# A change to a kernel

A Trainium2 kernel in Tile. Each change is traced through the code before it is run; then its result is given, and at the end why.

## The inputs

From the reference program:

~~~python
D_MODEL = 1024
BATCH = 1
SEQ = 256
DEPTH = 2
GRID_W = 64
CTX_LEN = 256
MIX_WIDTH = D_MODEL
N_BRANCH = 3
HEAD_DIM = 128
ATT_HEADS = MIX_WIDTH // HEAD_DIM
ATT_KV_HEADS = ATT_HEADS // 4
ATT_WIDTH = ATT_HEADS * HEAD_DIM
KV_WIDTH = ATT_KV_HEADS * HEAD_DIM
Q_BLOCK = 128
ROPE_THETA = 10000.0
HG_KDIM = 128
HG_HEADS = MIX_WIDTH // HG_KDIM
HG_VDIM = MIX_WIDTH // HG_HEADS
HG_KWIDTH = HG_HEADS * HG_KDIM
HG_VWIDTH = HG_HEADS * HG_VDIM
HG_CHUNK = 64
HG_MIN_F = 1e-6
HY_WIDTH = MIX_WIDTH
HY_ORDER = 2
HY_SHORT = 3
HY_BANDS = 16
HY_EMB = 1 + 2 * HY_BANDS
HY_FILTER_HIDDEN = 64
HY_FAST_DECAY = 0.3
HY_SLOW_DECAY = 1.5
HY_TARGET = 1e-2
HY_MIN_DECAY = math.log(HY_TARGET) / HY_SLOW_DECAY
HY_MAX_DECAY = math.log(HY_TARGET) / HY_FAST_DECAY
D_FF = 4 * D_MODEL
EPS = 1e-6
F32 = jnp.float32
IN_TOTAL = (ATT_WIDTH + 2 * KV_WIDTH + 3 * HG_KWIDTH + 2 * HG_VWIDTH
            + (HY_ORDER + 1) * HY_WIDTH + N_BRANCH * D_MODEL)
_first_inputs = setup_inputs
~~~

The reference program's inputs, by name, type and shape:

~~~text
x: float32 [1, 256, 1024]
c: float32 [1, 1024]
ctx: float32 [1, 256, 1024]
c_ctx: float32 [1024]
ada_w: float32 [2, 1024, 6144]
ada_b: float32 [2, 6144]
norm1_g: float32 [2, 1024]
norm2_g: float32 [2, 1024]
w_in: float32 [2, 1024, 12800]
q_norm_g: float32 [2, 128]
k_norm_g: float32 [2, 128]
hg_lb_raw: float32 [2, 2, 1024]
hg_norm_g: float32 [2, 128]
hy_short_w: float32 [2, 3, 3072]
hy_short_b: float32 [2, 3072]
hy_filt_w1: float32 [2, 33, 64]
hy_filt_b1: float32 [2, 64]
hy_filt_w2: float32 [2, 64, 64]
hy_filt_b2: float32 [2, 64]
hy_filt_w3: float32 [2, 64, 4096]
hy_freq: float32 [2, 2, 64]
hy_bias: float32 [2, 2, 1024]
w_branch: float32 [2, 3, 1024, 1024]
w_out: float32 [2, 1024, 1024]
w_mlp1: float32 [2, 1024, 4096]
w_mlp2: float32 [2, 4096, 1024]
~~~

## The kernel

This version passes the check below. Parts that the changes do not touch are left out, as marked.

~~~python
import heapq
import math
import re
from contextlib import ExitStack, contextmanager
from itertools import chain
from types import SimpleNamespace
import numpy as np
import concourse.bass as bass
import concourse.tile as tile
from concourse import mybir
from concourse.masks import make_identity
F32 = mybir.dt.float32
F32R = mybir.dt.float32r
U8 = mybir.dt.uint8
AF = mybir.ActivationFunctionType
ALU = mybir.AluOpType
AX = mybir.AxisListType
P = 128
D = 1024
KT = D // P
NL = 256
NC = 256
NT = NL + NC
DEPTH = 2
HEADS = 8
EPS = 1e-6
MIN_F = 1e-6
ATT_SCALE = P ** -0.5
C_Q, C_K, C_V = 0, 1024, 1280
C_HQ, C_HF, C_HB, C_HI, C_HG = 1536, 2560, 3584, 4608, 5632
C_HY = 6656
C_GT = 9728
PAR = {}
_off = 0
for _n, _w in (("n1g", 16), ("n2g", 16), ("qg", 2), ("kg", 2), ("lbraw", 32), ("hgn", 2),
               ("sw", 2 * 72), ("sb", 2 * 24), ("hb", 2 * 16), ("adab", 96)):
    PAR[_n] = (_off, _w)
    _off += _w
NPAR = _off
RING = 66
WBUF = 4
LOOK = 4
FIRST = 9
AHEAD = 2
MARGIN = 16
WINDOW = 400
GATE = 8
CAPS = {"ring": RING, "raw": WBUF, "whi": WBUF, "wlo": WBUF, "small": 32, "psum": 8}
class VT:
    __slots__ = ("name", "shape", "dt", "pool", "real", "slot", "left", "writer", "readers", "end", "live", "n")
    def __init__(self, name, shape, dt, pool):
        self.name, self.shape, self.dt, self.pool = name, tuple(shape), dt, pool
        self.real = self.slot = None
        self.left = 0
        self.writer, self.readers = None, []
        self.end = 0.0
        self.live = False
class View:
    __slots__ = ("vt", "path", "shape")
    def __init__(self, vt, path=(), shape=None):
        self.vt, self.path, self.shape = vt, path, tuple(shape if shape is not None else vt.shape)
    def __getitem__(self, idx):
        ix = idx if isinstance(idx, tuple) else (idx,)
        shp = []
        for i, n in enumerate(self.shape):
            if i >= len(ix):
                shp.append(n)
            elif isinstance(ix[i], slice):
                shp.append(len(range(*ix[i].indices(n))))
        return View(self.vt, self.path + (("getitem", idx),), shp)
    def rearrange(self, pat, **kw):
        l, r = (x.strip() for x in pat.split("->"))
        tok = lambda x: [g.strip("()").split() for g in re.findall(r"\([^)]*\)|\S+", x)]
        size = dict(kw)
        for g, n in zip(tok(l), self.shape):
            known = [size[a] for a in g if a in size]
            for a in g:
                if a not in size:
                    size[a] = n // int(np.prod(known)) if known else n
        return View(self.vt, self.path + (("rearrange", (pat, kw)),), [int(np.prod([size[a] for a in g])) for g in tok(r)])
    def unsqueeze(self, d):
        shp = list(self.shape)
        shp.insert(d, 1)
        return View(self.vt, self.path + (("unsqueeze", d),), shp)
    def to_broadcast(self, shape):
        return View(self.vt, self.path + (("to_broadcast", shape),), shape)
    def ap(self):
        a = self.vt.real
        for m, x in self.path:
            if m == "getitem":
                a = a[x]
            elif m == "rearrange":
                a = a.rearrange(x[0], **x[1])
            else:
                a = getattr(a, m)(x)
        return a
    def free(self):
        return int(np.prod(self.shape[1:]))
class Op:
    __slots__ = ("eng", "calls", "cost", "prio", "succ", "ndep", "ready", "allocs", "uses", "start", "fin", "seq", "lat")
ENGS = ("tensor", "vector", "scalar", "gpsimd", "sync")
PSUM_CAP = {"pd": 3, "pm": 6}
HELD_CAP = {"att": 2, "adaps": 1, "po": 2, "fsum": 1, "ss": 1}
class Plan:
    def __init__(self, tc):
        self.tc, self.nc = tc, tc.nc
        self.ops = []
        self.prio = 0.0
        self.dprio = None
        self.act_after = None
        self.gate = None
        self.wip = None
        self.group = None
        self.engines = {e: EngProxy(self, e) for e in ENGS}
    def cost(self, eng, m, outs, ins, kw):
        n = max([v.free() for v in outs] or [1])
        if eng == "tensor":
            o = outs[0]
            if m == "transpose":
                return 108.0
            if o.shape[0] <= 32:
                return n / 2.4
            f32r = ins[0].vt.dt == F32R
            return max(n, 128) / 2.4 + 1.0 if f32r else 4 * max(n, 64) / 2.4 + 4.0
        if eng == "vector":
# ... lines 126 to 134 left out
        if m == "dma_start":
            return 465.0 if eng == "sync" else 100.0
        if eng == "scalar":
            if m == "preload_act_table_set":
                return 1300.0
            x = sum(93 for k in ("scale", "bias", "accum_out") if isinstance(kw.get(k), View))
            return 93 + 0.84 * n + x
        if eng == "gpsimd":
            return 80 + (1.0 if m == "memset" else 2.33) * n
        return 465.0
    def record(self, eng, calls):
# ... lines 146 to 148 left out
        op.seq = len(self.ops)
        op.prio = self.prio if self.dprio is None or eng != "sync" else self.dprio
        op.lat = 0.0
        deps = set()
        seen = {}
        for m, a, kw in calls:
            outs, ins = [], []
            for k, v in list(enumerate(a)) + list(kw.items()):
                if isinstance(v, View):
                    (outs if k in ("out", "accum_out", "ap", 0) else ins).append(v)
            op.cost += self.cost(eng, m, outs, ins, kw)
            if eng == "sync" or m == "dma_start":
                sz = max((v.free() * v.shape[0] * 4 for v in outs + ins), default=0)
                op.lat = sz / 330.0
# ... lines 163 to 182 left out
        if eng == "scalar" and self.act_after is not None:
            deps.add(self.act_after)
        if self.gate is not None and (eng == "sync" or op.allocs):
            deps.add(self.gate)
        if self.wip is not None and op.allocs:
# ... lines 188 to 195 left out
    def schedule(self, caps, margin, window):
        SEM = 200.0
        lat = {(a, b): 140.0 for a in ENGS for b in ENGS}
        for e in ENGS:
            lat["tensor", e], lat[e, "tensor"], lat[e, "gpsimd"], lat["gpsimd", e] = 210.0, 280.0, 200.0, 140.0
        wait = {e: [] for e in ENGS}
        rdy = {e: [] for e in ENGS}
# ... lines 203 to 218 left out
        def can(o, t):
            far = rank[o] - front > window
            for vt in o.allocs:
# ... lines 222 to 234 left out
                if not av:
                    return None
                if far and key == "ring" and len(av) <= margin:
                    return None
                t = max(t, av[0][0])
# ... lines 240 to 328 left out
    def issue(self, order, alloc):
        for o in order:
            for vt in o.allocs:
                if vt.real is None:
                    alloc(vt)
            eng = getattr(self.nc, o.eng)
            for m, a, kw in o.calls:
                res = lambda v: v.ap() if isinstance(v, View) else v
                getattr(eng, m)(*[res(v) for v in a], **{k: res(v) for k, v in kw.items()})
class EngProxy:
    def __init__(self, plan, eng):
        self.plan, self.eng = plan, eng
    def __getattr__(self, m):
        def call(*a, **kw):
            p = self.plan
            if p.group is not None:
                p.group.append((m, a, kw))
                return None
            return p.record(self.eng, [(m, a, kw)])
        return call
class Job:
    def __init__(self, src, rhs, n, evac, kind="fm", pre=None, fill=1.0):
        self.src, self.rhs, self.n, self.evac = src, rhs, n, evac
        self.kind, self.pre, self.fill = kind, pre, fill
        self.raw = self.hi = self.lo = None
class Kern:
    def __init__(self, tc, ins, out, es, dbg=None):
        self.tc, self.ins, self.out = tc, ins, out
# ... lines 357 to 364 left out
        mk = lambda name, **kw: es.enter_context(tc.tile_pool(name=name, bufs=1, **kw))
# ... lines 366 to 369 left out
    def nm(self, s):
        self.uid += 1
        return f"{s}_{self.uid}"
    def alloc(self, vt):
        if vt.pool in ("pd", "pm"):
            vt.real = self.psum.tile(list(vt.shape), vt.dt, tag=f"bank{vt.slot}", name=vt.name)
        else:
            vt.real = self.slots.tile(list(vt.shape), vt.dt, tag=f"{vt.pool}{vt.slot}", name=vt.name)
    def V(self, shape, s, dt, pool):
        return View(VT(self.nm(s), shape, dt, pool))
    def T(self, s="t", dt=F32):
        return self.V([P, 512], s, dt, "ring")
    def R(self, s="r"):
        return self.T(s, F32R)
    def PM(self, s="pm"):
        return self.V([P, 512], s, F32, "pm")
    def PD(self, s="pd"):
        return self.V([P, 512], s, F32, "pd")
    def S(self, shape, s="s", dt=F32):
        return self.V(shape, s, dt, "small")
    def fixed(self, real, shape, name, dt):
        vt = VT(name, shape, dt, "const")
        vt.real = real
        return View(vt)
    def C(self, shape, name, dt=F32):
        return self.fixed(self.cpool.tile(shape, dt, tag=name, name=name), shape, name, dt)
    def DR(self, shape, name):
        return self.fixed(self.dpool.tile(shape, F32, name=name), shape, name, F32)
    def mm3(self, ps, w, x, start, stop, skip=False):
        kw = {"skip_group_check": True} if skip else {}
        mm = self.nc.tensor.matmul
        outer, self.plan.group = self.plan.group, []
        mm(ps, lhsT=w[0], rhs=x[0], start=start, stop=False, **kw)
        mm(ps, lhsT=w[0], rhs=x[1], start=False, stop=False, **kw)
        mm(ps, lhsT=w[1], rhs=x[0], start=False, stop=stop, **kw)
        g, self.plan.group = self.plan.group, outer
        if outer is not None:
            outer += g
            return None
        return self.plan.record("tensor", g)
    @contextmanager
    def together(self):
        self.plan.group = []
        yield
        g, self.plan.group = self.plan.group, None
        self.plan.record("tensor", g)
    def mmt(self, ps, x, w, start, stop):
        mm = self.nc.tensor.matmul
        self.plan.group = []
        mm(ps, lhsT=x[0], rhs=w[0], start=start, stop=False, skip_group_check=True)
        mm(ps, lhsT=x[1], rhs=w[0], start=False, stop=False, skip_group_check=True)
        mm(ps, lhsT=x[0], rhs=w[1], start=False, stop=stop, skip_group_check=True)
        g, self.plan.group = self.plan.group, None
        return self.plan.record("tensor", g)
    def split(self, src, hi, lo, pool_lo=False, vec_hi=False):
        if vec_hi:
            self.nc.vector.tensor_copy(hi, src)
        else:
            self.nc.scalar.copy(hi, src)
        (self.nc.gpsimd if pool_lo else self.nc.vector).tensor_tensor(out=lo, in0=src, in1=hi, op=ALU.subtract)
    def load_const(self, name, shape, split=False, q=None):
        q = q or self.nc.sync
        ap = self.ins[name]
        if not split:
# ... lines 434 to 444 left out
    def dump(self, name, ap):
        if name in self.dbg:
            self.nc.sync.dma_start(out=self.dbg[name], in_=ap)
    def spawn(self, gen, line=None, depth=2):
        self.plan.prio = self.cur * 1000.0 + 500.0
        hist = self.lines.setdefault(line, [])
        if line and len(hist) >= depth:
            self.plan.wip = hist[-depth]
        for _ in gen:
            pass
        self.plan.wip = None
        hist.append(self.plan.ops[-1])
    def fill(self, gen, j0, j1, steps):
        self.fillers.append([gen, j0, j1, steps, 0])
    def run_fillers(self, i):
        self.plan.prio = i * 1000.0 + 700.0
        for f in list(self.fillers):
            gen, j0, j1, steps, did = f
            want = steps * (i - j0 + 1) / (j1 - j0) if i < j1 else 1e9
            while f[4] < want:
                f[4] += 1
                try:
                    next(gen)
                except StopIteration:
                    self.fillers.remove(f)
                    break
    def run_jobs(self):
        heads = []
        for i, j in enumerate(self.jobs):
            self.cur = i
            if i >= 3:
                self.plan.gate = heads[i - 3]
            if j.pre:
                self.plan.prio = (i - 2) * 1000.0
                j.pre()
            self.plan.prio = (i - LOOK) * 1000.0
            gate = self.plan.gate
            self.plan.gate = heads[max(0, i - GATE)] if heads else None
            raw, hi, lo = (self.V([P, 1024], n, dt, n) for n, dt in (("raw", F32), ("whi", F32R), ("wlo", F32R)))
            self.nc.sync.dma_start(out=raw, in_=j.src)
            self.split(raw, hi, lo)
            self.plan.gate = gate
            rhs = j.rhs()
            self.plan.prio = i * 1000.0
            head = None
            if j.kind == "fm":
                ps = self.PD()
                w = [t.rearrange("p (k c) -> p k c", k=8) for t in (hi, lo)]
                for k in range(8):
                    o = self.mm3(ps[:, :j.n], [t[:, k, :] for t in w], [t[:, :j.n] for t in rhs[k]], k == 0, k == 7)
                    head = head or o
                res = ps[:, :j.n]
            else:
                half, acc = j.half, j.acc
                if half == 0:
                    acc["ps"] = [self.PD("pdt") for _ in range(j.n // 256)]
                w = [t.rearrange("p (k c) -> p k c", k=4) for t in (hi, lo)]
                for b, ps in enumerate(acc["ps"]):
                    for c in range(2):
                        tk = slice((2 * b + c) * P, (2 * b + c + 1) * P)
                        for k in range(4):
                            xh, xl = rhs[half * 4 + k]
                            o = self.mmt(ps[:, c * 256:(c + 1) * 256], (xh[:, tk], xl[:, tk]), [t[:, k, :] for t in w],
                                         half == 0 and k == 0 and c == 0, half == 1 and k == 3 and c == 1)
                            head = head or o
                res = acc["ps"] if half == 1 else None
            heads.append(head)
            if res is not None:
                self.plan.prio = (i - 3) * 1000.0
                j.evac(res)
            self.run_fillers(i)
        self.plan.gate = None
    def tm_jobs(self, srcs, rhs, n, evac, **kw):
        acc = {}
        for h in range(2):
            j = Job(srcs[h], rhs, n, evac, kind="tm", **kw)
            j.half, j.acc = h, acc
            self.jobs.append(j)
    def fm(self, src, rhs, n, evac, **kw):
        self.jobs.append(Job(src, rhs, n, evac, **kw))
    def setup(self):
        nc, ins = self.nc, self.ins
        self.ident = self.C([P, P], "ident")
        make_identity(self.rnc, self.ident.vt.real)
        self.ones = self.C([P, P], "ones")
        nc.vector.memset(self.ones, 1.0 / 128.0)
        self.ones1 = self.C([P, 1], "ones1")
        nc.vector.memset(self.ones1, 1.0)
        self.eps = self.C([P, 1], "epsc")
        nc.vector.memset(self.eps, EPS)
        self.par = self.load_const("par", [P, NPAR])
    def late_consts(self):
        nc, ins = self.nc, self.ins
        self.rot = self.load_const("rot", [P, P])
        self.cos = self.load_const("ropec", [P, NL])
        self.sin = self.load_const("ropes", [P, NL])
        self.rmask = self.C([P, 512], "rmask")
        nc.vector.memset(self.rmask, 1.0)
        nc.vector.memset(self.rmask.rearrange("p (c t) -> p c t", t=P)[:, :, 0:1], 0.0)
        self.masks = self.C([P, 6, P], "masks", U8)
        for i in range(2):
            t = self.T("mskf")
            nc.sync.dma_start(out=t[:, :3 * P], in_=ins["masks"][:, i * 3 * P:(i + 1) * 3 * P])
            nc.vector.tensor_copy(self.masks[:, i * 3:(i + 1) * 3, :], t[:, :3 * P].rearrange("p (m x) -> p m x", m=3))
    def pv(self, name, i, w=1):
        o, tot = PAR[name]
        return self.par[:, o + i:o + i + w]
    def ada_prep(self):
        nc = self.nc
        cv = self.C([P, 16], "cv")
        nc.sync.dma_start(out=cv, in_=self.ins["cvec"])
        sg = self.S([P, 16], "csg")
        self.early = [nc.scalar.activation(out=sg, in_=cv, func=AF.Sigmoid)]
        self.cs = self.C([P, 8, 32], "cs")
        nc.vector.memset(self.cs, 0.0)
        nc.vector.tensor_tensor(out=self.cs[:, :, 0:2], in0=cv.rearrange("p (k v) -> p k v", v=2),
                                in1=sg.rearrange("p (k v) -> p k v", v=2), op=ALU.mult)
        self.modb = [[self.C([P, 16, 2], f"mod{l}_{b}") for b in range(3)] for l in range(DEPTH)]
        self.amod = [[self.C([P, 8, 2], f"amod{l}_{w}") for w in range(2)] for l in range(DEPTH)]
    def modsl(self, l, c, n):
        return self.modb[l][c // 16][:, c % 16:c % 16 + n, :]
    def ada_bank(self, l, b, wide=True):
        nc = self.nc
        ps = self.PM("adaps")
        for k in range(8):
            ws = []
            for j in range(0, 4, 2 if wide else 1):
                n = 1024 if wide else 512
                w = self.V([P, n], "adaw", F32, "raw" if wide else "ring")
                c0 = (4 * b + j) * 512
                nc.sync.dma_start(out=w, in_=self.ins["ada_w"][l, k * P:(k + 1) * P, c0:c0 + n])
                ws += [w[:, i:i + 512] for i in range(0, n, 512)]
            with self.together():
                for j in range(4):
                    nc.tensor.matmul(ps[32 * j:32 * j + 32, :], lhsT=self.cs[:, k, :], rhs=ws[j], start=k == 0, stop=k == 7)
            yield 100
        sb = self.T("adas")
        nc.scalar.copy(sb, ps)
        pt = self.PM("adat")
        for c in range(4):
            nc.tensor.transpose(pt[:, c * P:(c + 1) * P], sb[:, c * P:(c + 1) * P], self.ident)
        o = PAR["adab"][0] + l * 48 + b * 16
        nc.vector.tensor_tensor(
            out=self.modb[l][b].rearrange("p (j c) v -> p c j v", c=4),
            in0=pt.rearrange("p (c j u) -> p c j u", c=4, u=32)[:, :, :, 0:2],
            in1=self.par[:, o:o + 16].rearrange("p (j c) -> p c j", c=4).unsqueeze(3).to_broadcast([P, 4, 4, 2]),
            op=ALU.add)
        for which, chunk, g in ((0, 8, "n1g"), (1, 32, "n2g")):
            if chunk // 16 == b:
                nc.vector.scalar_tensor_tensor(
                    out=self.amod[l][which], in0=self.modsl(l, chunk, 8), scalar=1.0,
                    in1=self.pv(g, l * 8, 8).unsqueeze(2).to_broadcast([P, 8, 2]), op0=ALU.add, op1=ALU.mult)
        yield 600
    def norm_acc(self, m, xt, n):
        nc = self.nc
        sq = self.T("sq")[:, :n]
        nc.scalar.activation(out=sq, in_=xt, func=AF.Square, scale=1.0 / math.sqrt(8.0))
        if m == 0:
            self.sqa = sq
        elif m < 7:
            nc.gpsimd.tensor_tensor(out=self.sqa, in0=self.sqa, in1=sq, op=ALU.add)
        else:
            self.ss = self.PM("ss")
            nc.tensor.matmul(self.ss[:, :n], lhsT=self.ones, rhs=self.sqa, start=True, stop=False)
            nc.tensor.matmul(self.ss[:, :n], lhsT=self.ones, rhs=sq, start=False, stop=True)
    def rstd(self, ps, n, newton=True):
        nc = self.nc
        r = self.T("rstd")[:, :n]
        nc.scalar.activation(out=r, in_=ps, func=AF.Ln, bias=self.eps)
        nc.scalar.activation(out=r, in_=r, func=AF.Exp, scale=-0.5)
        if newton:
            t = self.T("nwt")[:, :n]
            nc.vector.tensor_tensor(out=t, in0=r, in1=r, op=ALU.mult)
            nc.vector.scalar_tensor_tensor(out=t, in0=ps, scalar=EPS, in1=t, op0=ALU.add, op1=ALU.mult)
            nc.vector.tensor_scalar(out=t, in0=t, scalar1=-0.5, scalar2=1.5, op0=ALU.mult, op1=ALU.add)
            nc.vector.tensor_tensor(out=r, in0=r, in1=t, op=ALU.mult)
        return r
    def norm_apply(self, l, which, x, n):
        nc = self.nc
        r = self.rstd(self.ss[:, :n], n)
        A = self.amod[l][which]
        B = self.modsl(l, which * 24, 8)
        h = []
        for k in range(8):
            y = self.T("y")[:, :n]
            nc.vector.tensor_tensor(out=y, in0=x[k], in1=r, op=ALU.mult)
            for v in range(n // 256):
                sl = slice(v * 256, (v + 1) * 256)
                if k % 2 == 0:
                    nc.scalar.activation(out=y[:, sl], in_=y[:, sl], func=AF.Identity,
                                         scale=A[:, k, v:v + 1], bias=B[:, k, v:v + 1])
                else:
                    nc.vector.tensor_scalar(out=y[:, sl], in0=y[:, sl], scalar1=A[:, k, v:v + 1],
                                            scalar2=B[:, k, v:v + 1], op0=ALU.mult, op1=ALU.add)
            hi, lo = self.R("hhi"), self.R("hlo")
            self.split(y, hi[:, :n], lo[:, :n], pool_lo=(k % 2 == 1))
            h.append((hi, lo))
        self.h = h
    def filter_tiles(self):
        self.hd = [[[self.DR([P, 1024], f"hd{l}_{o}_{b}") for b in range(4)] for o in range(2)] for l in range(DEPTH)]
        self.fr = [self.C([P, 16], f"fr{l}") for l in range(DEPTH)]
    def filter_consts(self):
        self.dft = self.load_const("dft", [P, 4 * P], split=True)
        yield 0
        self.idft = self.load_const("idft", [P, 4 * NL], split=True)
        yield 0
    def sine(self, ps, bcol, fcol, rows):
        nc = self.nc
# ... lines 653 to 658 left out
        nc.vector.tensor_scalar(out=t, in0=t, scalar1=magic, scalar2=None, op0=ALU.subtract)
        c1 = 6.28125
        c2 = float(np.float32(2 * math.pi - c1))
        nc.vector.scalar_tensor_tensor(out=a, in0=t, scalar=-c1, in1=a, op0=ALU.mult, op1=ALU.add)
        nc.vector.scalar_tensor_tensor(out=a, in0=t, scalar=-c2, in1=a, op0=ALU.mult, op1=ALU.add)
        nc.vector.tensor_scalar(out=a, in0=a, scalar1=3.1415925, scalar2=-3.1415925, op0=ALU.min, op1=ALU.max)
# ... lines 665 to 667 left out
    def filters_mlp(self, l):
        nc, ins = self.nc, self.ins
        w12 = self.T("w12")
        nc.sync.dma_start(out=w12[:, :452], in_=ins["fmlp"][l])
        zt = w12[:, 196:452]
        ps = self.PM("f1")
        nc.tensor.matmul(ps[:64, :256], lhsT=w12[:33, 0:64], rhs=zt[:33, :256], start=True, stop=True)
        h1 = self.sine(ps[:64, :256], w12[:64, 192:193], w12[:64, 193:194], 64)
        ps = self.PM("f2")
        nc.tensor.matmul(ps[:, :256], lhsT=w12[:64, 64:192], rhs=h1, start=True, stop=True)
        h2 = self.sine(ps[:, :256], w12[:, 194:195], w12[:, 195:196], P)
        keep = self.C([P, 256], f"h2_{l}", F32R)
        nc.vector.tensor_copy(keep, h2)
        nc.vector.tensor_tensor(out=keep[64:, :], in0=h2[64:, :], in1=keep[64:, :], op=ALU.subtract)
        return keep
    def filters_main(self, l, h2):
        nc, ins = self.nc, self.ins
        sums = self.PM("fsum")
        fc = []
        for half in range(2):
            t, hi, lo = self.T("fct"), self.R("fch"), self.R("fcl")
            nc.sync.dma_start(out=t, in_=ins["fcos"][:, half].rearrange("p k x -> p (k x)"))
            self.split(t, hi, lo)
            fc.append((hi, lo))
        for cq in range(4):
            win = []
            for dr in range(2):
                t = self.T("win")
                nc.sync.dma_start(out=t, in_=ins["window"][cq, dr])
                win.append(t)
            for o in range(2):
                w3, w3h, w3l = self.T("w3"), self.R("w3h"), self.R("w3l")
                nc.sync.dma_start(out=w3, in_=ins["hy_filt_w3"][l, cq, o])
                self.split(w3, w3h, w3l)
                fb = []
                for dr in range(2):
                    ps = self.PM("fps")
                    for half in range(2):
                        for i, w in enumerate((w3h, w3l)):
                            nc.tensor.matmul(ps[:, half * 256:(half + 1) * 256], lhsT=h2[:, half * P:(half + 1) * P],
                                             rhs=w[:, dr * 256:(dr + 1) * 256], start=i == 0, stop=i == 1)
                    t = self.T("ffb")
                    nc.vector.tensor_tensor(out=t, in0=ps, in1=win[dr], op=ALU.mult)
                    fb.append(t)
                s, d = self.T("fs"), self.T("fd")
                nc.gpsimd.tensor_tensor(out=s, in0=fb[0], in1=fb[1], op=ALU.add)
                nc.gpsimd.tensor_tensor(out=d, in0=fb[0], in1=fb[1], op=ALU.subtract)
                for t in fb:
                    nc.scalar.activation(out=t, in_=t, func=AF.Abs)
                nc.vector.tensor_tensor(out=fb[0], in0=fb[0], in1=fb[1], op=ALU.add)
                nc.gpsimd.tensor_tensor(out=fb[0][:, :256], in0=fb[0][:, :256], in1=fb[0][:, 256:], op=ALU.add)
                sd = []
                for t in (s, d):
                    hi, lo = self.R("fsh"), self.R("fsl")
                    self.split(t, hi, lo)
                    sd.append((hi, lo))
                with self.together():
                    for c in range(2):
                        i = o * 8 + cq * 2 + c
                        nc.tensor.matmul(sums[:, i:i + 1], lhsT=fb[0][:, c * P:(c + 1) * P], rhs=self.ones1, start=True, stop=True)
                for kind in range(2):
                    ps = self.PM("fh")
                    for par in range(2):
                        for half in range(2):
                            fs = slice(kind * 256 + par * P, kind * 256 + (par + 1) * P)
                            self.mm3(ps[:, par * 256:(par + 1) * 256], [t[:, fs] for t in fc[half]],
                                     [t[:, half * 256:(half + 1) * 256] for t in sd[kind]], half == 0, half == 1)
                    t = self.T("fhs")
                    nc.scalar.copy(t, ps)
                    nc.scalar.dma_start(out=self.hd[l][o][cq][:, kind * 512:(kind + 1) * 512], in_=t)
                yield 0
        tmp = self.S([P, 16], "frt")
        nc.vector.tensor_scalar(out=tmp, in0=sums[:, 0:16], scalar1=EPS, scalar2=None, op0=ALU.add)
        nc.vector.reciprocal(out=self.fr[l], in_=tmp)
    def softplus_parts(self, z, n):
        nc = self.nc
        t = self.T("sp")[:, :n]
        nc.scalar.activation(out=t, in_=z, func=AF.Abs)
        nc.scalar.activation(out=t, in_=t, func=AF.Exp, scale=-1.0)
        nc.scalar.activation(out=t, in_=t, func=AF.Ln, bias=1.0)
        nc.vector.scalar_tensor_tensor(out=t, in0=z, scalar=0.0, in1=t, op0=ALU.min, op1=ALU.subtract)
        return t
    def hg_lower(self):
        nc = self.nc
        r = self.par[:, PAR["lbraw"][0]:PAR["lbraw"][0] + 32].rearrange("p (l x) -> p l x", l=2)
        mx = self.S([P, 16], "lbm")
        e = self.S([P, 2, 16], "lbe")
# ... lines 755 to 766 left out
        nc.vector.tensor_scalar(out=self.olb, in0=self.lb, scalar1=-1.0, scalar2=1.0, op0=ALU.mult, op1=ALU.add)
    def hg_z(self, l, dr, hd, z):
        nc = self.nc
        ls = self.softplus_parts(z, 512)
# ... lines 771 to 775 left out
        else:
            i = dr * 8 + hd
            nc.scalar.activation(out=ls, in_=ls, func=AF.Exp)
            nc.vector.tensor_scalar(out=ls, in0=ls, scalar1=self.olb[:, i:i + 1], scalar2=self.lb[:, i:i + 1],
# ... lines 780 to 784 left out
    def hg_scan(self, l, hd, st, nq, outs):
        nc = self.nc
        V, A, G, PE = nc.vector, nc.scalar, nc.gpsimd, nc.tensor
# ... lines 788 to 792 left out
        V.tensor_tensor_scan(out=cf, data0=self.rmask, data1=lf, initial=0.0, op0=ALU.mult, op1=ALU.add)
        V.tensor_tensor_scan(out=cb[:, ::-1], data0=self.rmask, data1=lb_[:, ::-1], initial=0.0, op0=ALU.mult, op1=ALU.add)
        yield 1200
        ch = lambda t: t.rearrange("p (c t) -> p c t", t=P)
        dec, kht = [], []
        for d, (c_, k_, last) in enumerate(((cf, kf, P - 1), (cb, kb, 0))):
# ... lines 799 to 908 left out
        V.scalar_tensor_tensor(out=o[:, :nq], in0=po[:, :nq], scalar=self.pv("hgn", l), in1=sil[:, :nq], op0=ALU.mult, op1=ALU.mult)
        V.tensor_tensor(out=o[:, :nq], in0=o[:, :nq], in1=r, op=ALU.mult)
        self.dump(f"hg{l}_{hd}", o)
        yield 1300
    def hgrn_jobs(self, l, nq):
# ... lines 914 to 918 left out
        for pr in range(4):
            vt = {}
            def ev_v(pss, vt=vt):
                vt[0], vt[1] = self.T("v0"), self.T("v1")
                nc.scalar.copy(vt[0], pss[0])
                nc.scalar.copy(vt[1], pss[1])
            self.tm_jobs(wk(l, "tm", C_HI + pr * 256), rhs, 512, ev_v)
            for hd in (2 * pr, 2 * pr + 1):
                st[hd] = {"v": vt}
                def ev_z(z, hd=hd, dr=0):
                    s = st[hd]
                    s["kf" if dr == 0 else "kb"], s["lf" if dr == 0 else "lb"] = self.hg_z(l, dr, hd, z)
                def ev_q(z, hd=hd):
                    t = self.T("hq")
                    nc.scalar.copy(t[:, :nq], z)
                    st[hd]["q"] = t
                def ev_g(z, hd=hd):
                    t = self.softplus_parts(z, nq)
                    nc.scalar.activation(out=t, in_=t, func=AF.Exp)
                    nc.vector.tensor_tensor(out=t, in0=t, in1=z, op=ALU.mult)
                    st[hd]["sil"] = t
                    self.hg[hd] = self.T("hgo")
                    self.spawn(self.hg_scan(l, hd, st[hd], nq, self.hg), "hg", 3)
# ... lines 942 to 945 left out
    def hyena_unit(self, l, segs, u, outs):
        nc = self.nc
        V, A, G, PE = nc.vector, nc.scalar, nc.gpsimd, nc.tensor
# ... lines 949 to 952 left out
        c0 = segs[0][0]
# ... lines 954 to 1023 left out
    def hyena_jobs(self, l, nq):
# ... lines 1025 to 1028 left out
        for c in range(8):
# ... lines 1030 to 1033 left out
            for name, j in (("v", 2), ("x1", 0), ("x2", 1)):
                def ev(z, c=c, name=name, j=j, pr=pr, base=base):
                    ck = j * 8 + c
                    w = lambda i: self.pv("sw", l * 72 + i * 24 + ck)
                    if base == 0:
                        us[pr][name] = self.T("hyu")
                    t = us[pr][name][:, base:base + nq]
                    nc.scalar.activation(out=t, in_=z, func=AF.Identity, scale=w(1), bias=self.pv("sb", l * 24 + ck))
                    t3 = t.rearrange("p (s t) -> p s t", s=ns)
                    z3 = z.rearrange("p (s t) -> p s t", s=ns)
# ... lines 1044 to 1054 left out
    def rope_norm(self, raw, n, g, newton, outs):
        nc = self.nc
        V, A, G, PE = nc.vector, nc.scalar, nc.gpsimd, nc.tensor
        sq = self.T("qsq")[:, :n]
        A.activation(out=sq, in_=raw[:, :n], func=AF.Square)
        ps = self.PM("qss")
        PE.matmul(ps[:, :n], lhsT=self.ones, rhs=sq, start=True, stop=True)
        V.tensor_scalar(out=raw[:, :n], in0=raw[:, :n], scalar1=g, scalar2=None, op0=ALU.mult)
        pr = self.PM("qrot")
        PE.matmul(pr[:, :NL], lhsT=self.rot, rhs=raw[:, :NL], start=True, stop=True)
        r = self.rstd(ps[:, :n], n, newton=newton)
        t = self.T("qt")
        V.tensor_tensor(out=t[:, :NL], in0=pr[:, :NL], in1=self.sin, op=ALU.mult)
        G.tensor_tensor(out=raw[:, :NL], in0=raw[:, :NL], in1=self.cos, op=ALU.mult)
        G.tensor_tensor(out=raw[:, :NL], in0=raw[:, :NL], in1=t[:, :NL], op=ALU.add)
        V.tensor_tensor(out=raw[:, :n], in0=raw[:, :n], in1=r, op=ALU.mult)
        self.split(raw[:, :n], outs[0][:, :n], outs[1][:, :n])
        yield 2600
    def att_block(self, l, grp, qb, qs, ks, vs):
        nc = self.nc
        V, A, G, PE = nc.vector, nc.scalar, nc.gpsimd, nc.tensor
# ... lines 1076 to 1079 left out
        for i in range(4):
            q = qs[grp * 4 + i]
            qsl = [t[:, qb * P:(qb + 1) * P] for t in q]
            ps = self.PM("sco")
            self.mm3(ps[:, :nk], qsl, [t[:, k0:k0 + nk] for t in ks[grp]], True, True)
            mx = self.S([P, 1], "mx")
            V.tensor_reduce(out=mx, in_=ps[:, :nk], axis=AX.X, op=ALU.max)
            V.tensor_scalar(out=mx, in0=mx, scalar1=-ATT_SCALE, scalar2=None, op0=ALU.mult)
            pt = self.T("p")
            sm = self.S([P, 1], "sm")
            A.activation(out=pt[:, :nk], in_=ps[:, :nk], func=AF.Exp, scale=ATT_SCALE, bias=mx, accum_out=sm)
            V.reciprocal(out=sm, in_=sm)
            V.tensor_scalar(out=pt[:, :nk], in0=pt[:, :nk], scalar1=sm, scalar2=None, op0=ALU.mult)
            ps_.append(pt)
            yield 1200 if lat else 700
        po = self.PM("att")
        for j in range(nkt):
            pp = self.PM("ptr")
            with self.together():
                for i in range(4):
                    PE.transpose(pp[:, i * P:(i + 1) * P], ps_[i][:, j * P:(j + 1) * P], self.ident)
            th, tl = self.R("pth"), self.R("ptl")
            self.split(pp, th, tl)
            sc = k0 // P + j
            v = [t[sc // 2][:, (sc % 2) * 256 + grp * P:(sc % 2) * 256 + (grp + 1) * P] for t in vs]
            self.mm3(po, v, (th, tl), j == 0, j == nkt - 1)
            yield 600
        for i in range(4):
            nc.scalar.copy(self.att[grp * 4 + i][:, qb * P:(qb + 1) * P], po[:, i * P:(i + 1) * P])
        yield 100
        if qb == nqb_last(l):
            for i in range(4):
                self.dump(f"att{l}_{grp * 4 + i}", self.att[grp * 4 + i])
    def att_jobs(self, l, nq):
# ... lines 1114 to 1118 left out
        for g in range(2):
            def ev_k(z, g=g):
                t = self.T("kraw")
                nc.scalar.copy(t, z)
                ks[g] = (self.R("khi"), self.R("klo"))
                self.spawn(self.rope_norm(t, 512, self.pv("kg", l), True, ks[g]))
            self.fm(self.win_src(l, "fm", C_K + g * P), rhs, 512, ev_k)
        def ev_v(pss):
            for b in range(2):
                vs[0][b], vs[1][b] = self.R("avh"), self.R("avl")
                self.split(pss[b], vs[0][b], vs[1][b])
        self.tm_jobs(self.win_src(l, "tm", C_V), rhs, 512, ev_v)
        for hd in range(8):
            def ev_q(z, hd=hd):
                t = self.T("qraw")
                nc.scalar.copy(t[:, :nq], z)
                qs[hd] = (self.R("qhi"), self.R("qlo"))
                self.att[hd] = self.T("atto")
                self.spawn(self.rope_norm(t, nq, self.pv("qg", l), False, qs[hd]))
                if hd % 4 == 3:
                    for qb in range(nq // P):
                        self.spawn(self.att_block(l, hd // 4, qb, qs, ks, vs), "att", 2)
            self.fm(self.win_src(l, "fm", C_Q + hd * P), rhs, nq, ev_q)
    def sigmoid(self, z, n):
        t = self.softplus_parts(z, n)
        self.nc.scalar.activation(out=t, in_=t, func=AF.Exp)
        return t
    def merge_jobs(self, l, nq, which):
        nc = self.nc
        gates = {}
# ... lines 1149 to 1151 left out
            def split_act(br=br):
                pass
                acts[br] = []
                t = (self.att, self.hg, self.hy)[br]
                for k in range(8):
                    hi, lo = self.R("ahi"), self.R("alo")
                    self.split(t[k][:, :nq], hi[:, :nq], lo[:, :nq], pool_lo=(k % 2 == 1))
                    acts[br].append((hi, lo))
            def ev_g(z, br=br, m=0):
                gates[br, m] = self.sigmoid(z, nq)
            def ev_b(z, br=br, m=0, bi=bi):
                g = gates[br, m]
                nc.vector.tensor_tensor(out=g, in0=g, in1=z, op=ALU.mult)
                if bi == 0:
                    self.mrg[m] = g
                else:
                    nc.gpsimd.tensor_tensor(out=self.mrg[m], in0=self.mrg[m], in1=g, op=ALU.add)
                if bi == 2:
                    hi, lo = self.R("mhi"), self.R("mlo")
                    self.split(self.mrg[m], hi[:, :nq], lo[:, :nq])
                    self.mact[m] = (hi, lo)
# ... lines 1173 to 1183 left out
    def resid(self, l, m, ps, ga, nq, xsrc, xdst, extra=None):
        nc = self.nc
        xo = self.T("xold")
        nc.sync.dma_start(out=xo[:, :nq], in_=xsrc[m][:, :nq])
        if extra is not None:
            nc.vector.tensor_tensor(out=extra, in0=extra, in1=ps, op=ALU.add)
            ps = extra
        xn = self.T("xnew")
        for v in range(nq // 256):
            sl = slice(v * 256, (v + 1) * 256)
            nc.vector.scalar_tensor_tensor(out=xn[:, sl], in0=ps[:, sl], scalar=self.modsl(l, ga * 8 + m, 1)[:, 0, v:v + 1],
                                           in1=xo[:, sl], op0=ALU.mult, op1=ALU.add)
        nc.sync.dma_start(out=xdst[m][:, :nq], in_=xn[:, :nq])
        return xn
    def out_jobs(self, l, nq, xsrc, xdst):
        def pre():
            self.x = {}
        for m in range(8):
            def ev(z, m=m):
                xn = self.resid(l, m, z, 2, nq, xsrc, xdst)
                self.x[m] = xn[:, :nq]
                self.norm_acc(m, xn[:, :nq], nq)
            self.fm(self.ins["w_out"][l, m], lambda: [self.mact[k] for k in range(8)], nq, ev, pre=pre if m == 0 else None)
    def mlp_jobs(self, l, nq, xsrc, xdst, nxt):
        nc = self.nc
        acts, acc = {}, {}
        def pre():
            self.norm_apply(l, 1, self.x, nq)
        def w1(lo_, hi_):
            for qd, m in [(i // 8, i % 8) for i in range(lo_, hi_)]:
                def ev(z, m=m, qd=qd):
                    t = self.T("relu")[:, :nq]
                    nc.scalar.activation(out=t, in_=z, func=AF.Relu)
                    nc.vector.tensor_tensor(out=t, in0=t, in1=t, op=ALU.mult)
                    hi, lo = self.R("ghi"), self.R("glo")
                    self.split(t, hi[:, :nq], lo[:, :nq], pool_lo=(m % 2 == 1))
                    acts[qd, m] = (hi, lo)
                self.fm(self.ins["w_mlp1"][l, qd * 8 + m], lambda: self.h, nq, ev, pre=pre if (qd, m) == (0, 0) else None)
        def w2(qd):
            for m in range(8):
                def ev(z, m=m):
                    if qd == 0:
                        acc[m] = self.T("macc")[:, :nq]
                        nc.scalar.copy(acc[m], z)
                    elif qd < 3:
                        nc.vector.tensor_tensor(out=acc[m], in0=acc[m], in1=z, op=ALU.add)
                    else:
                        if m == 0:
                            self.x = {}
                        xn = self.resid(l, m, z, 5, nq, xsrc, xdst, extra=acc[m])
                        if nxt:
                            self.x[m] = xn[:, :nq]
                            self.norm_acc(m, xn[:, :nq], nq)
                self.fm(self.ins["w_mlp2"][l, qd, m], lambda: [acts[qd, k] for k in range(8)], nq, ev)
        w1(0, 8 + AHEAD)
        for qd in range(4):
            w2(qd)
            if qd < 3:
                w1(8 * (qd + 1) + AHEAD, min(8 * (qd + 2) + AHEAD, 32))
    def win_src(self, l, kind, col):
        if kind == "fm":
            return self.ins["w_in"][l, col // P]
        return [self.ins["w_tm"][l, {C_V: 0}.get(col, 1 + (col - C_HI) // 256), h] for h in range(2)]
    def build(self):
        nc = self.nc
        pl = self.plan
        pl.prio = -9e6
        self.setup()
        self.ada_prep()
        h2 = [self.filters_mlp(l) for l in range(DEPTH)]
        pre = nc.scalar.preload_act_table_set("natural_log_exp_and_others")
        for i in self.early:
            i.succ.append(pre)
            pre.ndep += 1
        pl.act_after = pre
        self.xd = [[self.DR([P, 512], f"xd{i}_{m}") for m in range(8)] for i in range(3)]
        self.filter_tiles()
        filt, ada = self.filters_main(0, h2[0]), self.ada_bank(0, 0, wide=False)
        for i in range(FIRST):
            pl.dprio, pl.prio = -7e6, -4e5
            next(filt, None)
        self.x = {}
        pl.dprio, pl.prio = -6e6, -8e6
        for m in range(8):
            t = self.T("x0")
            nc.sync.dma_start(out=t, in_=self.ins["xT"][m])
            self.x[m] = t
            self.norm_acc(m, t, 512)
        pl.dprio, pl.prio = -5e6, -7e6
        for _ in ada:
            pass
        for _ in range(9 - FIRST):
            pl.dprio, pl.prio = -4e6, -4e5
            next(filt, None)
        pl.dprio = None
        pl.prio = -6e5
        self.hg_lower()
        self.late_consts()
        pl.prio = -5e5
        self.norm_apply(0, 0, self.x, 512)
        self.fill(self.filter_consts(), 8, 20, 8)
        self.fill(chain(self.ada_bank(0, 1), self.ada_bank(0, 2)), 40, 96, 20)
        self.mact, self.mrg = {}, {}
        xd = self.xd
        xsrcs = [self.ins["xT"], xd[0], xd[1], xd[2]]
        for l in range(DEPTH):
            nq = 512 if l == 0 else 256
            last = l == DEPTH - 1
            self.hgrn_jobs(l, nq)
            if l > 0:
                first = [j for j in self.jobs if j.kind == "tm"][-8]
                def pre(l=l):
                    pass
                    self.norm_apply(l, 0, self.x, 512)
                first.pre = pre
            self.hyena_jobs(l, nq)
            self.att_jobs(l, nq)
            self.merge_jobs(l, nq, None)
            self.out_jobs(l, nq, xsrcs[2 * l], xd[2 * l])
            mark = len(self.jobs)
            dst = self.out if last else xd[1]
            self.mlp_jobs(l, nq, xd[2 * l], dst, not last)
            if not last:
                n = len(self.jobs)
                self.fill(self.ada_bank(l + 1, 0), mark + 4, n - 12, 10)
                self.fill(self.filters_main(l + 1, h2[l + 1]), mark + 2, n - 4, 10)
                self.fill(chain(self.ada_bank(l + 1, 1), self.ada_bank(l + 1, 2)), n, n + 64, 20)
        self.run_jobs()
        order = self.plan.schedule(CAPS, MARGIN, WINDOW)
        self.plan.issue(order, self.alloc)
def nqb_last(l):
    return 3 if l == 0 else 1
def body(tc, ins, out, dbg=None):
    with ExitStack() as es:
        es.enter_context(tc.manual_schedule())
        Kern(tc, ins, out, es, dbg).build()
def _consts():
    f64 = np.float64
    c = {}
    n = NL
    t = np.arange(n, dtype=f64)
    m = np.arange(256)
    order = np.concatenate([m[0::2], m[1::2]])
    om = np.pi * (order + 0.5) / 256.0
    ph = om[:, None] * (t[None, :] + 0.5)
    plus, minus = np.cos(ph) + np.sin(ph), np.cos(ph) - np.sin(ph)
    grp = [plus[:128], minus[:128], plus[128:], minus[128:]]
    c["dft"] = np.concatenate([g[:, :128].T for g in grp], axis=1)
    c["idft"] = np.concatenate([g / 512.0 for g in grp], axis=1)
    tau = om[None, :] * t[:, None]
    fc = np.stack([np.cos(tau), -np.sin(tau)])
    c["fcos"] = fc.reshape(2, 2, 128, 256).transpose(2, 1, 0, 3)
    tl = np.linspace(0.0, 1.0, n, dtype=np.float32)[:, None]
    w = np.float32(2.0 * math.pi / n) * np.arange(n, dtype=np.float32)[:, None]
    f = np.linspace(1e-4, 15, 16, dtype=np.float32)[None, :]
    c["zfeat"] = np.concatenate([tl, np.cos(f * w), -np.sin(f * w)], axis=-1).T
    lo, hi = math.log(1e-2) / 1.5, math.log(1e-2) / 0.3
    deltas = np.abs(np.linspace(lo, hi, D, dtype=np.float32))
    win = np.exp(-tl * deltas)
    w0b = win[:128].copy()
    w0b[0] = 0.0
    c["window"] = np.stack([np.stack([win[:128], win[128:]]), np.stack([w0b, win[128:]])]).reshape(2, 2, P, 4, 256).transpose(3, 0, 2, 1, 4).reshape(4, 2, P, 512)
    inv = (10000.0 ** (-np.arange(0, 64, 2, dtype=np.float32) / 64)).astype(np.float32)
    row = np.repeat(np.arange(4), 64).astype(np.float32)
    col = np.tile(np.arange(64), 4).astype(np.float32)
    ar, ac = row[:, None] * inv, col[:, None] * inv
    ang = np.concatenate([ar, ar, ac, ac], axis=-1)
    c["ropec"], c["ropes"] = np.cos(ang).T, np.sin(ang).T
    rot = np.zeros((P, P))
    for b in (0, 64):
        for i in range(32):
            rot[b + i + 32, b + i] = -1.0
            rot[b + i, b + i + 32] = 1.0
    c["rot"] = rot
    c = {k: np.ascontiguousarray(v, dtype=np.float32) for k, v in c.items()}
    s, tt = np.meshgrid(np.arange(P), np.arange(P), indexing="ij")
    same = lambda b: s // b == tt // b
    c["masks"] = np.stack([same(64), same(32), same(16), same(8) & (s < tt), same(8) & (s > tt), s == tt],
                          axis=1).astype(np.float32).reshape(P, 6 * P)
    return c
def layout(inp):
    a = {k: np.asarray(v) for k, v in inp.items()}
    d = _consts()
    pc = lambda v: v.reshape(v.shape[:-1] + (-1, P))
    xt = np.concatenate([a["x"][0], a["ctx"][0]], axis=0)
    d["xT"] = xt.T.reshape(KT, P, NT)
    d["cvec"] = np.stack([a["c"][0], a["c_ctx"]], axis=-1).reshape(KT, P, 2).transpose(1, 0, 2).reshape(P, 16)
    d["ada_w"] = a["ada_w"]
    tile_w = lambda w: w.reshape(DEPTH, KT, P, -1, P).transpose(0, 3, 2, 1, 4).reshape(DEPTH, -1, P, KT * P)
    d["w_in"] = tile_w(a["w_in"])
    cols = np.concatenate([a["w_in"][:, :, C_V:C_V + 256], a["w_in"][:, :, C_HI:C_HI + 1024]], axis=2)
    d["w_tm"] = cols.reshape(DEPTH, 2, 4, P, 5, 256).transpose(0, 4, 1, 3, 2, 5).reshape(DEPTH, 5, 2, P, 1024)
    d["w_branch"] = np.stack([tile_w(a["w_branch"][:, b]) for b in range(3)], axis=1)
    d["w_out"] = tile_w(a["w_out"])
    d["w_mlp1"] = tile_w(a["w_mlp1"])
    d["w_mlp2"] = np.stack([tile_w(a["w_mlp2"][:, q * D:(q + 1) * D]) for q in range(4)], axis=1)
    fv = np.stack([a["hy_filt_b1"], a["hy_freq"][:, 0], a["hy_filt_b2"], a["hy_freq"][:, 1]], axis=-1)
    fm = np.zeros((DEPTH, P, 452), np.float32)
    fm[:, :33, 0:64] = a["hy_filt_w1"]
    fm[:, :64, 64:128] = fm[:, :64, 128:192] = a["hy_filt_w2"]
    fm[:, :64, 192:196] = fm[:, 64:, 192:196] = fv
    fm[:, :33, 196:452] = d.pop("zfeat")
    d["fmlp"] = fm
    w3 = a["hy_filt_w3"].reshape(DEPTH, 64, 2, 2, 4, 256).transpose(0, 4, 2, 1, 3, 5).reshape(DEPTH, 4, 2, 64, 512)
    d["hy_filt_w3"] = np.concatenate([w3, w3], axis=3)
    par = np.zeros((P, NPAR), np.float32)
    def put(name, v):
        o, w = PAR[name]
        par[:, o:o + w] = v.reshape(w, P).T
    for name, key in (("n1g", "norm1_g"), ("n2g", "norm2_g"), ("qg", "q_norm_g"), ("kg", "k_norm_g"),
                      ("lbraw", "hg_lb_raw"), ("hgn", "hg_norm_g"), ("sw", "hy_short_w"), ("sb", "hy_short_b"),
                      ("hb", "hy_bias"), ("adab", "ada_b")):
        put(name, a[key])
    d["par"] = par
    return {k: np.ascontiguousarray(v) for k, v in d.items()}
def kernel(**inputs):
    import concourse.bacc as _bacc
    from concourse.bass_utils import run_bass_kernel_spmd as _run
    nc = _bacc.Bacc("TRN2", target_bir_lowering=False, num_devices=1)
    arrays, aps = {}, {}
    for name, a in layout(inputs).items():
        arrays[f"in_{name}"] = a
        aps[name] = nc.dram_tensor(f"in_{name}", a.shape, mybir.dt.from_np(a.dtype), kind="ExternalInput").ap()
    out = nc.dram_tensor("out_0", (KT, P, NL), F32, kind="ExternalOutput").ap()
    with tile.TileContext(nc) as tc:
        body(tc, aps, out)
    r = _run(nc, [arrays], core_ids=[0])
    got = r.results[0]["out_0"]
    return np.ascontiguousarray(got.reshape(D, NL).T).reshape(1, NL, D)
~~~

## The check

Each version is built for the chip and then run in the instruction-level simulator with its race detector on. The run must end, and the outputs must be finite and agree with the reference within bounds. A version can fail by a data race, a semaphore race, a deadlock, NaN or inf, wrong values, a read of memory that it has not written, or a refusal by the build. The simulator fills memory that was never written with NaN and refuses most reads of bytes that still belong to an earlier tile. Tile gives a tile its slot at its first write; tiles of one tag take their slots in the order in which the code first writes them, while other ready work may be reordered; a deadlock over slots is found when the kernel is built.

## Change 1, to the kernel above

~~~diff
--- before.py
+++ after.py
@@ -12,6 +12,7 @@
 F32 = mybir.dt.float32
 F32R = mybir.dt.float32r
 U8 = mybir.dt.uint8
+BF16 = mybir.dt.bfloat16
 AF = mybir.ActivationFunctionType
 ALU = mybir.AluOpType
 AX = mybir.AxisListType
@@ -37,7 +38,7 @@
     PAR[_n] = (_off, _w)
     _off += _w
 NPAR = _off
-RING = 66
+RING = 62
 WBUF = 4
 LOOK = 4
 FIRST = 9
@@ -563,6 +564,36 @@
         self.amod = [[self.C([P, 8, 2], f"amod{l}_{w}") for w in range(2)] for l in range(DEPTH)]
     def modsl(self, l, c, n):
         return self.modb[l][c // 16][:, c % 16:c % 16 + n, :]
+    def ada_rows(self):
+        nc = self.nc
+        pt = self.PM("cst")
+        t = self.S([P, 16], "csv")
+        nc.vector.tensor_copy(t.rearrange("p (v k) -> p k v", k=8), self.cs[:, :, 0:2])
+        nc.tensor.transpose(pt[:16, :P], t, self.ident)
+        t = self.T("csr")
+        nc.scalar.copy(t[:16, :P], pt[:16, :P])
+        dr = self.DR([16, P], "crow")
+        nc.sync.dma_start(out=dr, in_=t[:16, :P])
+        self.crow = self.C([P, 2, D], "crowb")
+        nc.sync.dma_start(out=self.crow.rearrange("p v x -> p (v x)"),
+                          in_=dr.rearrange("r x -> (r x)").unsqueeze(0).to_broadcast([P, 2 * D]))
+    def ada_vec(self, l, c0, c1):
+        nc = self.nc
+        for ch in range(c0, c1):
+            w = self.V([P, D], "adav", F32, "raw")
+            nc.sync.dma_start(out=w, in_=self.ins[f"ada_t{l}"][ch - (16 if l == 0 else 0)])
+            o = PAR["adab"][0] + l * 48 + ch
+            m = self.modb[l][ch // 16][:, ch % 16, :]
+            for v in range(2):
+                junk = self.V([P, D], "junk", BF16, "ring")
+                nc.vector.scalar_tensor_tensor(out=junk, in0=w, scalar=1.0, in1=self.crow[:, v, :], op0=ALU.mult, op1=ALU.mult,
+                                               accum_out=m[:, v:v + 1])
+            nc.vector.tensor_scalar(out=m, in0=m, scalar1=self.par[:, o:o + 1], scalar2=None, op0=ALU.add)
+            yield 0
+            for which, chunk, g in ((0, 8, "n1g"), (1, 32, "n2g")):
+                if chunk <= ch < chunk + 8:
+                    nc.vector.tensor_scalar(out=self.amod[l][which][:, ch - chunk, :], in0=m, scalar1=1.0,
+                                            scalar2=self.pv(g, l * 8 + ch - chunk), op0=ALU.add, op1=ALU.mult)
     def ada_bank(self, l, b, wide=True):
         nc = self.nc
         ps = self.PM("adaps")
@@ -1250,6 +1281,7 @@
         pl.prio = -9e6
         self.setup()
         self.ada_prep()
+        self.ada_rows()
         h2 = [self.filters_mlp(l) for l in range(DEPTH)]
         pre = nc.scalar.preload_act_table_set("natural_log_exp_and_others")
         for i in self.early:
@@ -1282,7 +1314,7 @@
         pl.prio = -5e5
         self.norm_apply(0, 0, self.x, 512)
         self.fill(self.filter_consts(), 8, 20, 8)
-        self.fill(chain(self.ada_bank(0, 1), self.ada_bank(0, 2)), 40, 96, 20)
+        self.fill(self.ada_vec(0, 16, 40), 90, 134, 25)
         self.mact, self.mrg = {}, {}
         xd = self.xd
         xsrcs = [self.ins["xT"], xd[0], xd[1], xd[2]]
@@ -1303,11 +1335,13 @@
             mark = len(self.jobs)
             dst = self.out if last else xd[1]
             self.mlp_jobs(l, nq, xd[2 * l], dst, not last)
+            if last:
+                self.fill(self.ada_vec(1, 40, 48), mark, mark + 48, 9)
             if not last:
                 n = len(self.jobs)
-                self.fill(self.ada_bank(l + 1, 0), mark + 4, n - 12, 10)
+                self.fill(self.ada_vec(0, 40, 48), mark + 4, n - 20, 9)
+                self.fill(self.ada_vec(1, 0, 40), mark + 4, n - 8, 41)
                 self.fill(self.filters_main(l + 1, h2[l + 1]), mark + 2, n - 4, 10)
-                self.fill(chain(self.ada_bank(l + 1, 1), self.ada_bank(l + 1, 2)), n, n + 64, 20)
         self.run_jobs()
         order = self.plan.schedule(CAPS, MARGIN, WINDOW)
         self.plan.issue(order, self.alloc)
@@ -1368,7 +1402,9 @@
     xt = np.concatenate([a["x"][0], a["ctx"][0]], axis=0)
     d["xT"] = xt.T.reshape(KT, P, NT)
     d["cvec"] = np.stack([a["c"][0], a["c_ctx"]], axis=-1).reshape(KT, P, 2).transpose(1, 0, 2).reshape(P, 16)
-    d["ada_w"] = a["ada_w"]
+    d["ada_w"] = a["ada_w"][:1, :, :2048]
+    wt = a["ada_w"].transpose(0, 2, 1).reshape(DEPTH * 48, P, D)
+    d["ada_t0"], d["ada_t1"] = wt[16:48], wt[48:]
     tile_w = lambda w: w.reshape(DEPTH, KT, P, -1, P).transpose(0, 3, 2, 1, 4).reshape(DEPTH, -1, P, KT * P)
     d["w_in"] = tile_w(a["w_in"])
     cols = np.concatenate([a["w_in"][:, :, C_V:C_V + 256], a["w_in"][:, :, C_HI:C_HI + 1024]], axis=2)
~~~

### Trace

1. Hunks in order.
 - `BF16` is added.
 - `RING` goes from 66 to 62, which also feeds `CAPS["ring"]`.
 - `ada_rows` is new: PM bank "cst", small tile "csv", ring tile "csr", DRAM tile `crow`, constant "crowb" [P, 2, 1024] F32.
 - `ada_vec` is new: a "raw" slot per chunk, two bf16 "junk" ring tiles, writes to `modb` and `amod`.
 - `build` calls `ada_rows`. Three fills of `ada_bank` become fills of `ada_vec` over chunk ranges (0,16,40), (0,40,48), (1,0,40), (1,40,48).
 - `layout` cuts `ada_w` to layer 0, 2048 columns, and adds `ada_t0` and `ada_t1`.

2. Space. Four ring slots of 512 fp32 return 4 × 2048 = 8192 bytes per partition. "crowb" takes 2 × 1024 × 4 = 8192 bytes. The constants and the ring balance. A "junk" tile is 1024 × 2 = 2048 bytes, the size of a ring slot. No net growth.

3. `ada_rows`: is the row order right? `t.rearrange("p (v k) -> p k v", k=8)` puts cs[p,k,v] at column v*8+k. The transpose gives row v*8+k with 128 values p. The flat DRAM index is v*1024 + k*128 + p, which is `crow[v, d]` with d = k*128+p. `cs` is written by the multiply in `ada_prep`, which is recorded earlier. The transpose takes a [128,16] input and a [16,128] fp32 output, within one PSUM bank. VectorE and ScalarE touch PSUM or SBUF only; the DMA goes from SBUF to DRAM and back. The write and read of `crow` share one VT, and `record` keeps a `deps` set, though its filling is partly left out. Values agree.

4. The dot product. `wt` reshapes `ada_w` transposed to (96, 128, 1024): entry l*48+ch, row p, is output column ch*128+p. `ada_vec` puts partition p of chunk ch into `m[:, v]`, which matches `modsl` indexing by chunk. The bias column is `PAR["adab"][0] + l*48 + ch`. For l = 0 the index is ch−16, from 0 to 31 of `wt[16:48]`; for l = 1 it is ch, 0 to 47. Both are in range. The remaining `ada_bank(0, 0)` reads columns 0 to 2047 only, within the cut array. The operands are two SBUF tensors at partition 0 and an fp32 accumulator; the bf16 output is discarded. The accumulator lands in fp32, so precision is kept in the part that is used. Whether the builder objects to a bf16 `out` next to an fp32 `accum_out`, the Trainium skill does not say.

5. Timing of the fills decides who records the write first. The number of jobs of layer 0 must be counted; parts of the job functions are left out, but the weight columns fix it. hgrn: HF, HB, HQ, HG for 8 heads give 32 fm jobs, plus 4 × 2 tm jobs, so 40. Hyena: 8 × 3 = 24. Attention: 2 + 2 + 8 = 12. Merge: 24 gate columns plus 3 × 8 branch columns, 48. Sum 124. Out jobs are 124 to 131. `mark` = 132, and mlp runs from 132 to 195, so n = 196.

6. Fill `ada_vec(0, 16, 40)`, 90, 134, 25: `want = 25*(i-89)/44`. First trip, i = 90: 0.57, one `next`, chunk 16. i = 123: 25*34/44 = 19.3, twenty steps, chunks 16 to 35 are reached. Resid gates at jobs 124 to 131 use `modsl(l, 2*8 + m, 1)`, chunks 16 to 23. Those writes are already recorded. Closed for the gates.

7. Next consumer: `norm_apply(0, 1, ...)`, which is `pre` of mlp job 132. It reads B = chunks 24 to 31 and `amod[0][1][:, 0:8, :]`, written for chunks 32 to 39. In `run_jobs` `j.pre()` runs at the head of iteration 132, while `self.run_fillers(i)` is at the tail. So only fillers through i = 131 count: want = 25*42/44 = 23.86. The loop `while f[4] < want` stops at 24 steps. Is 24 enough for 24 chunks?

8. The generator body: load, two reductions, bias add, then `yield 0`, then `for which, chunk, g in ...` with the write of `self.amod`. The yield stands before that write. The k-th `next` therefore writes `modb` of chunk 15+k and first finishes `amod` of chunk 14+k. After 24 steps `modb` of chunk 39 is recorded, and `amod[0][1]` holds columns 0 to 6 (chunks 32 to 38). Column 7, for chunk 39, waits for step 25, which comes at i = 132 (want 24.4), after `pre` of job 132.

9. What the read does: in `norm_apply`, k = 7 is odd, so `nc.vector.tensor_scalar(... scalar1=A[:, k, v:v + 1] ...)` reads `amod0_1` column 7 on VectorE for v = 0 and 1. It is recorded before any writer of those bytes. No dependency can lead from a later op to it. Its priority, 130000, is also ahead of the filler's 132700. `amod0_1` is a constant-pool tile of its own, with no memset. Column 7 has never been written and is NaN filled. Were the read let through, the multiplication would carry it into `y`, then `self.h[7]`, then every mlp1 product.

10. Could the job count be off by enough to save it? Safety would need the first mlp job at index 133 or later, that is, one more job in layer 0. The weight columns give exactly 124 before the out jobs, with N at most 512 per job, and the other hgrn/hyena splits are by 128-column blocks. The left-out lines do not show otherwise. The count holds.

11. Remaining fills. `ada_vec(0, 40, 48)` runs 136 to 176 and its chunks serve resid at jobs 188 to 195: in time, and i ≥ j1 drains it. `ada_vec(1, 0, 40)` is drained by 188, before the layer 1 `pre` at 196 or later. `ada_vec(1, 40, 48)` runs from 328 to 376, before jobs 384 onward. For layer 1 the `amod` is complete because the drain includes the last step. These three close.

12. Weighing. One fault stands: the scale column for chunk 39 of layer 0's second norm is read before anything writes it, on every schedule, since record order fixes it. It is a read of never-written SBUF. The forecast is that the version fails at that read.

Verdict before the run: it reads memory that it has not written, or goes out of bounds (chance of passing: 7 in 100).

### Result

The version read memory that it had not written, or went out of bounds.

~~~text
RuntimeError: Attempt to read data for sbuf tensor amod0_1_86 (id: 20) accessed memory that's uninitialized
~~~

## Trying a fix

Steps 7 to 9 found this: `amod0_1_86` in the message is `self.amod[0][1]`, and its unwritten column 7 belongs to chunk 39. The `yield 0` of `ada_vec` must follow the `amod` write, so that the 24 steps before job 132 finish 24 chunks.

~~~diff
--- before.py
+++ after.py
@@ -590,9 +590,9 @@
                                                accum_out=m[:, v:v + 1])
             nc.vector.tensor_scalar(out=m, in0=m, scalar1=self.par[:, o:o + 1], scalar2=None, op0=ALU.add)
-            yield 0
             for which, chunk, g in ((0, 8, "n1g"), (1, 32, "n2g")):
                 if chunk <= ch < chunk + 8:
                     nc.vector.tensor_scalar(out=self.amod[l][which][:, ch - chunk, :], in0=m, scalar1=1.0,
                                             scalar2=self.pv(g, l * 8 + ch - chunk), op0=ALU.add, op1=ALU.mult)
+            yield 0
     def ada_bank(self, l, b, wide=True):
         nc = self.nc
~~~

Step 24 runs at i = 131, since 23 is below 25*42/44 = 23.86, and now records column 7 before `pre` of job 132. The other fills are drained before their readers. No tile, slot or instruction is added. The remaining risk is a fault behind this read, such as the accuracy of the fp32 dot products or the `crow` round trip; both look sound. Chance of passing: 90 in 100.

The patched version passed the check.

The run confirms that moving `yield 0` closes the read. Chip behaviour was not run. The patch cures the recording order and gives up nothing of the change. The forecast's "Step 24 runs at i = 131" is false: at i = 130 the value is 25*41/44 = 23.3, so step 24 runs there, one job earlier. Ending the fill's window at 131 or sooner would also drain it before job 132.

## Why change 1 failed

A writer recorded after its reader gives that reader no dependency to wait for. The rule is read from `record`, whose dependency lines are partly left out; the result agrees with it. Before the change, the fill of `ada_bank(0, 1)` and `ada_bank(0, 2)` ended its window at 96, so it was drained long before this `norm_apply`. A chip would be harmed: the scale would be whatever bytes the column held (not run).

The trace in hindsight. The verdict was right by the right cause; steps 6 to 9 decided it, above all the count of steps set against the position of `yield 0`. Step 5's 124 rests on left-out lines of `hgrn_jobs`, `hyena_jobs` and `merge_jobs`, inferred from column widths; the results agree with it. Step 4's doubt about a bf16 `out` beside an fp32 `accum_out` is settled for the builder and the simulator: the patched version keeps those lines and passes. No second fault showed.

To carry over. When precomputation moves into a generator stepped by a filler schedule, count the steps taken before the consumer's `pre` is recorded, and check which writes stand after the last `yield` reached by then.
